# A change to a kernel

A Trainium2 kernel in Tile for eight cores. Each change is traced through the code before it is run; then its result is given, and at the end why.

## The inputs

From the reference program:

~~~python
D_MODEL = 1024
BATCH = 1
SEQ = 1024
DEPTH = 2
N_META = 16
CONV_WIDTH = 4
NORM_EPS = 1e-6
RG_WIDTH = 2 * D_MODEL
RG_BLOCK = 256
RG_BLOCKS = RG_WIDTH // RG_BLOCK
RG_C = 8.0
DN_HEAD_DIM = 128
DN_QK_HEADS = D_MODEL // DN_HEAD_DIM
DN_V_HEADS = 2 * DN_QK_HEADS
DN_QK_WIDTH = DN_QK_HEADS * DN_HEAD_DIM
DN_V_WIDTH = DN_V_HEADS * DN_HEAD_DIM
DN_CONV_CH = 2 * DN_QK_WIDTH + DN_V_WIDTH
DN_PROJ = DN_CONV_CH + DN_V_WIDTH + 4 * DN_V_HEADS
CHUNK = 64
N_A_LAYERS = (DEPTH + 1) // 2
N_B_LAYERS = DEPTH // 2
kernel_name = "hybrid_rglru_gdn_meta_encoder"
_drawn_inputs = setup_float32
def setup_float32(seed: int = 0) -> dict:
    key = jax.random.key(0)
    ks = jax.random.split(key, 16)
    nrm = jax.random.normal
    f32 = jnp.float32
    a0 = jax.random.uniform(ks[8], (N_A_LAYERS, 2, RG_WIDTH), f32, 0.9, 0.999)
    dt = jax.random.uniform(ks[13], (N_B_LAYERS, 2, DN_V_HEADS), f32, 0.001, 0.1)
    return {
        "x": nrm(ks[0], (BATCH, SEQ, D_MODEL), f32),
        "meta_tokens": nrm(ks[1], (N_META, D_MODEL), f32),
        "norm_w": 1.0 + 0.1 * nrm(ks[2], (DEPTH, 2, D_MODEL), f32),
        "rg_w_in": nrm(ks[3], (N_A_LAYERS, D_MODEL, 2 * RG_WIDTH), f32) * D_MODEL ** -0.5,
        "rg_conv_w": nrm(ks[4], (N_A_LAYERS, CONV_WIDTH, RG_WIDTH), f32) * CONV_WIDTH ** -0.5,
        "rg_conv_b": 0.01 * nrm(ks[5], (N_A_LAYERS, RG_WIDTH), f32),
        "rg_gate_w": nrm(ks[6], (N_A_LAYERS, 2, 2, RG_BLOCKS, RG_BLOCK, RG_BLOCK), f32) * RG_BLOCK ** -0.5,
        "rg_gate_b": 0.1 * nrm(ks[7], (N_A_LAYERS, 2, 2, RG_BLOCKS, RG_BLOCK), f32),
        "rg_lambda": jnp.log(a0) - jnp.log1p(-a0),
        "rg_w_out": nrm(ks[9], (N_A_LAYERS, RG_WIDTH, D_MODEL), f32) * RG_WIDTH ** -0.5,
        "dn_w_in": nrm(ks[10], (N_B_LAYERS, D_MODEL, DN_PROJ), f32) * D_MODEL ** -0.5,
        "dn_conv_w": nrm(ks[11], (N_B_LAYERS, CONV_WIDTH, DN_CONV_CH), f32) * CONV_WIDTH ** -0.5,
        "dn_a_log": jnp.log(jax.random.uniform(ks[12], (N_B_LAYERS, 2, DN_V_HEADS), f32, 1.0, 16.0)),
        "dn_dt_bias": jnp.log(jnp.expm1(dt)),
        "dn_norm_w": 1.0 + 0.1 * nrm(ks[14], (N_B_LAYERS, DN_HEAD_DIM), f32),
        "dn_w_out": nrm(ks[15], (N_B_LAYERS, DN_V_WIDTH, D_MODEL), f32) * DN_V_WIDTH ** -0.5,
    }
def setup_float32(seed=0):
    import zlib
    import numpy as np
    out = dict(_drawn_inputs(seed))
    spreads = {}
    factors = {}
    for name, (base, spread) in spreads.items():
        noise = np.random.default_rng([zlib.crc32(name.encode()), seed]).standard_normal(out[name].shape)
        drawn = base * np.exp(spread * noise) if base else spread * noise
        out[name] = __import__('jax').numpy.asarray(drawn.astype(out[name].dtype))
    for name, factor in factors.items():
        out[name] = (out[name] * factor).astype(out[name].dtype)
    return out
def setup_inputs():
    return {k: jnp.asarray(v).astype(jnp.bfloat16) for k, v in setup_float32(0).items()}
~~~

## The kernel

This version passes the check below. Parts that the changes do not touch are left out, as marked.

~~~python
from concourse import mybir, bass
from concourse.kernels.custom_comms.mesh import tile_mesh_alltoall_device
BF = mybir.dt.bfloat16
F32 = mybir.dt.float32
A = mybir.AluOpType
AF = mybir.ActivationFunctionType
G8 = [list(range(8))]
R8 = ("core_a", "core_b", "hbm")
EPS = 1e-6
T = 1040
TOKCH = [(0, 400), (400, 384), (784, 256)]
def input_shard_spec():
    return {
        "rg_conv_w": (None, None, R8),
        "rg_conv_b": (None, R8),
        "rg_gate_w": (None, None, None, R8, None, None),
        "rg_gate_b": (None, None, None, R8, None),
        "rg_lambda": (None, None, R8),
        "dn_a_log": (None, None, R8),
        "dn_dt_bias": (None, None, R8),
    }
def bc(ap, n, axis):
    ap = ap.unsqueeze(axis)
    shape = list(ap.shape)
    shape[axis] = n
    return ap.broadcast_to(shape)
class Act:
    TABLED = (AF.Exp, AF.Ln, AF.Tanh, AF.Silu, AF.Sqrt)
    def __init__(self, tc):
        self.tc, self.s = tc, tc.nc.scalar
        self.seen, self.fence = [], None
        self.info = mybir.DependencyInfo(mybir.DependencyClass.NoSync, mybir.DependencyReason.DATA)
    def phase(self, name):
        f = self.s.preload_act_table_set(name)
        for i in self.seen + ([self.fence] if self.fence is not None else []):
            self.tc.add_manual_dep(f.ins, i.ins.name, self.info, reason="activation phase")
        self.seen, self.fence = [], f
    def activation(self, out, in_, func, **kw):
        i = self.s.activation(out, in_, func, **kw)
        if func in self.TABLED:
            if self.fence is not None:
                self.tc.add_manual_dep(i.ins, self.fence.ins.name, self.info, reason="activation phase")
            self.seen.append(i)
        return i
    def __getattr__(self, n):
        return getattr(self.s, n)
LNEXP, TANHEXP, SQRT, SILU = "natural_log_exp_and_others", "exp_and_others", "sqrt_and_others", "silu_and_others"
def kernel(tc, ins, outs):
    nc = tc.nc
    V, P, PE, SY = nc.vector, nc.gpsimd, nc.tensor, nc.sync
    S = Act(tc)
# ... lines 52 to 56 left out
    def exchange2(os_, is_, **pattern):
        with tc.collective(replica_groups=G8, shared_outs=os_, sems=2) as cc:
            inc = [cc.remote_dma_broadcast_einops(o, i, remote_sem=s_, **pattern) for o, i, s_ in zip(os_, is_, cc.sems)]
            for o, n, s_ in zip(os_, inc, cc.sems):
                cc.wait_inc(s_, n, acquire=[o])
    from contextlib import ExitStack
    es = ExitStack()
    with es:
        cst = es.enter_context(tc.sbuf_pool(name="cst", bufs=1))
        def ctile(shape, dt, name):
            return cst.tile(shape, dt, name=name)
# ... lines 68 to 80 left out
        def wtile(shape, dt, name):
            return pw_.tile(shape, dt, name=name)
# ... lines 83 to 88 left out
        wo1 = pwo.tile([128, 8, 2, 1024], BF, name="wo1")
        hT = pwo.tile([128, 8, 130], BF, name="hT")
        oA = [pwo.tile([128, 8, 130], BF, name=f"oA{c}") for c in range(2)]
        ot = [pwo.tile([128, 8, 130], BF, name=f"ot{c}") for c in range(2)]
# ... lines 93 to 95 left out
        w1 = pa.tile([128, 8, 512], BF, name="w1")
        gw = pa.tile([128, 2, 2, 2, 256], BF, name="gw")
        xo = pa.tile([128, 1024], BF, name="xo")
        mo = pa.tile([2, 1024], BF, name="mo")
        prow = pa.tile([54, 128], BF, name="prow")
        prow2 = pa.tile([17, 128], BF, name="prow2")
        xT = pa.tile([128, 8, T], BF, name="xT")
        xb = pa.tile([128, 2, T + 3], BF, name="xb")
        zs = pa.tile([128, 2, T], BF, name="zs")
        xc = pa.tile([128, 2, T], BF, name="xc")
        rsx = pa.tile([128, T], F32, name="rsx")
        px = esx.enter_context(tc.sbuf_pool(name="px", bufs=1))
        xin = [px.tile([128, 4, 1024], BF, name=f"xin{i}") for i in range(2)]
        xm = px.tile([16, 1024], BF, name="xm")
# ... lines 110 to 159 left out
        def sel(o, i, pat, base, cm, op=A.is_ge, fill=0.0):
            P.affine_select(out=o, in_=i, pattern=pat, compare_op=op, fill=fill, base=base, channel_multiplier=cm)
# ... lines 162 to 207 left out
        def mmA(name):
            return psA.tile([128, 512], F32, name=name, tag="mm", bufs=5)
        def col(i):
            return pc[:, i:i + 1]
        with tc.psum_pool(name="psT", bufs=1) as psT:
            def params():
                pT = psT.tile([128, 8, 128], BF, name="pT", tag="tp", bufs=3)
                PE.transpose(pT[:, 0, 0:54], prow[:], ident[0:54, 0:54])
                V.tensor_copy(pc[:, 0:54], pT[:, 0, 0:54])
            def fold(h):
                for k in range(8):
                    V.tensor_scalar(w1[:, k, 256 * h:256 * h + 256], w1[:, k, 256 * h:256 * h + 256], col(o_nw + k), None, A.mult)
            sqx = px.tile([128, 8, 400], BF, name="sqx")
            groups = ((0, 1, 2, 3), (4, 5, 6), (7, 8))
            for gi, (g0, gn) in enumerate(TOKCH):
                for t in groups[gi]:
# ... lines 224 to 227 left out
                    pT = psT.tile([128, 8, 128], BF, name="pT", tag="tp", bufs=3)
# ... lines 229 to 245 left out
            pT = psT.tile([128, 8, 128], BF, name="pT", tag="tp", bufs=3)
            PE.transpose(pT[:, 0, 0:17], prow2[:], ident[0:17, 0:17])
            V.tensor_copy(pc[:, 54:71], pT[:, 0, 0:17])
            pT = psT.tile([128, 8, 128], BF, name="pT", tag="tp", bufs=3)
# ... lines 250 to 252 left out
            pT = psT.tile([128, 8, 128], BF, name="pT", tag="tp", bufs=3)
# ... lines 254 to 258 left out
        with tc.sbuf_pool(name="sA", bufs=1, reuse_waits="tile") as sA, tc.sbuf_pool(name="wkA", bufs=2, reuse_waits="tile") as wkA:
            dgA = sA.tile([128, 2, 4, 128], BF, name="dgA")
# ... lines 261 to 263 left out
            hgb = sA.tile([128, 8], F32, name="hgb")
            V.tensor_scalar(hgb[:], pc[:, o_gb:o_gb + 8], 0.5, None, A.mult)
            lam = pc[:, o_lam:o_lam + 4]
            sp = sA.tile([128, 4, 4], F32, name="sp")
# ... lines 268 to 271 left out
            V.tensor_scalar(sp[:, 2, :], sp[:, 0, :], 0.0, None, A.max)
            V.tensor_tensor(sp[:, 3, :], sp[:, 1, :], sp[:, 2, :], A.add)
            csh = sA.tile([128, 4], F32, name="csh")
            cs1 = sA.tile([128, 4], F32, name="cs1")
# ... lines 276 to 278 left out
            P.memset(xb[:, :, T + 1:T + 3], 0.0)
            def proj(m, evac):
                for (t0, n) in TOKCH:
                    pp = mmA("pp")
                    for k in range(8):
                        PE.matmul(pp[:, 0:n], lhsT=w1[:, k, 128 * m:128 * m + 128], rhs=xT[:, k, t0:t0 + n], start=(k == 0), stop=(k == 7))
                    evac(pp, t0, n)
            for c in range(2):
                proj(c, lambda pp, t0, n: V.tensor_tensor(xb[:, c, 1 + t0:1 + t0 + n], pp[:, 0:n], rsx[:, t0:t0 + n], A.mult))
            for k in range(8):
                P.tensor_scalar(wB[:, k, 0:768], wB[:, k, 0:768], col(o_nw + 16 + k), None, A.mult)
            V.tensor_tensor(wab[:], wab[:], bc(pc[:, o_nw + 16:o_nw + 24], 8, 2), A.mult)
            S.phase(TANHEXP)
            for c in range(2):
                for (t0, n) in TOKCH:
# ... lines 294 to 298 left out
                    else:
                        V.tensor_scalar(xc[:, c, t0:t0 + n], pp[:, 0:n], col(o_cb + c), None, A.add)
            def zev(c):
                def f(pp, t0, n):
                    V.tensor_tensor(zs[:, c, t0:t0 + n], pp[:, 0:n], rsx[:, t0:t0 + n], A.mult)
                return f
            pend, hlast = {}, []
            def gates(c, d):
                tr = wkA.tile([128, T], F32, name="tr", tag="f32", bufs=6)
                ti = wkA.tile([128, T], BF, name="ti", bufs=4)
                for g, dst in ((0, tr), (1, ti)):
# ... lines 310 to 315 left out
                    if g == 0:
                        av = wkA.tile([128, T], F32, name="av", tag="f32", bufs=6)
                        a2 = wkA.tile([128, T], F32, name="a2", tag="f32", bufs=6)
# ... lines 319 to 321 left out
                        V.tensor_scalar(a2[:], a2[:], -1.0, None, A.max)
                V.tensor_scalar(ti[:], ti[:], 1.0, None, A.add)
                V.tensor_tensor(ti[:], ti[:], xc[:, c, :], A.mult)
                pend[c, d] = (av, a2, ti)
            def zproj(c):
                proj(2 + c, zev(c))
            def zgate(c):
                tz = wkA.tile([128, T], BF, name="tz", bufs=1)
                S.activation(tz[:], zs[:, c], AF.Tanh, scale=0.5)
                V.tensor_scalar(tz[:], tz[:], 1.0, None, A.add)
                V.tensor_tensor(zs[:, c], tz[:], zs[:, c], A.mult)
            def roots(c):
                for d in range(2):
                    av, a2, ti = pend[c, d]
                    sq = wkA.tile([128, T], BF, name="sq")
                    S.activation(sq[:], a2[:], AF.Sqrt, bias=one1[:])
                    V.tensor_tensor(ti[:], ti[:], sq[:], A.mult)
                    pend[c, d] = (av, ti)
            def scans(c):
                hh = []
                for d in range(2):
                    av, ti = pend[c, d]
                    h = wkA.tile([128, T], BF, name=f"h{d}")
                    if d == 0:
                        V.tensor_tensor_scan(h[:], av[:], ti[:], 0.0, A.mult, A.add)
                    else:
                        V.tensor_tensor_scan(h[:, ::-1], av[:, ::-1], ti[:, ::-1], 0.0, A.mult, A.add)
                    hh.append(h)
                hlast[:] = hh
                hs = wkA.tile([128, T], BF, name="hs", bufs=1)
                V.tensor_tensor(hs[:], hh[0][:], hh[1][:], A.add)
                V.tensor_tensor(oA[c][:, :, 0:2], hs[:, 0:16].rearrange("p (r t) -> p r t", t=2), zs[:, c, 0:16].rearrange("p (r t) -> p r t", t=2), A.mult)
                V.tensor_tensor(oA[c][:, :, 2:130], hs[:, 16:].rearrange("p (r t) -> p r t", t=128), zs[:, c, 16:].rearrange("p (r t) -> p r t", t=128), A.mult)
# ... lines 355 to 375 left out
        def warm(psum, rhs, n, behind=None):
            for _ in range(n):
                m = PE.matmul(psum, lhsT=ones[:], rhs=rhs, start=True, stop=True)
                if behind is not None:
                    tc.add_manual_dep(m.ins, behind.ins.name, S.info, reason="order")
        with tc.sbuf_pool(name="sM", bufs=1) as sM:
            pwm = mmA("pwm")
            h1 = sM.tile([128, 8, 130], F32, name="h1")
            py = [psM.tile([128, 512], F32, name=f"py{b}") for b in range(3)]
            def pyv(m):
                return py[m // 3][:, (m % 3) * 130:(m % 3) * 130 + 130]
            for c in range(2):
                if c == 1:
                    warm(pwm[:], hlast[0][:, 0:512], 18, behind)
                for m in range(8):
                    for r in range(8):
                        behind = PE.matmul(pyv(m), lhsT=wo1[:, r, c, 128 * m:128 * m + 128], rhs=ot[c][:, r, :], start=(c == 0 and r == 0 and m % 3 == 0), stop=(c == 1 and r == 7), skip_group_check=True)
            w1q = sM.tile([128, 8], F32, name="w1q")
            V.tensor_scalar(w1q[:], pc[:, o_nw + 8:o_nw + 16], 0.25, None, A.mult)
            grp = [(0, 3), (3, 3), (6, 2)]
            sqy = sM.tile([128, 8, 130], BF, name="sqy")
            yw = sM.tile([128, 8, 130], BF, name="yw")
# ... lines 398 to 404 left out
            rs = sM.tile([128, 2, 130], F32, name="rs")
            rsb = sM.tile([128, 130], BF, name="rsb")
            S.activation(rs[:, 0, :], pss[:, 0:130], AF.Ln, scale=1.0 / 1024, bias=epsb[:])
            S.activation(rsb[:], rs[:, 0, :], AF.Exp, scale=-0.5)
            sq1 = sM.tile([128, 8, 130], BF, name="sq1")
            pss2 = mmA("pss2")
            for q in range(2):
                k4 = slice(4 * q, 4 * q + 4)
                V.tensor_tensor(yw[:, k4], yw[:, k4], bc(rsb[:], 4, 1), A.mult)
                V.tensor_tensor(h1[:, k4], yw[:, k4], hT[:, k4], A.add)
                S.activation(sq1[:, k4], h1[:, k4], AF.Square)
                for m in range(4 * q, 4 * q + 4):
# ... lines 417 to 420 left out
            for q in range(2):
                k4 = slice(4 * q, 4 * q + 4)
                y2 = sM.tile([128, 4, 130], BF, name=f"y2_{q}")
# ... lines 424 to 442 left out
        R = {}
        ready = set()
        done = set()
        NPS = {"ps": 6, "pq": 2}
        def ps(name, tag="ps"):
            return psD.tile([128, 4, 128], F32, name=name, tag=tag, bufs=NPS[tag])
        def psl(name, tag="ps"):
            return psD.tile([128, 512], F32, name=name, tag=tag, bufs=NPS[tag])
        def tr(p, i, src, C):
            K = src.shape[0]
            PE.matmul(p[0:C, i, 0:K], lhsT=src, rhs=ident[0:K, 0:K], start=True, stop=True)
        def w(name, tag, bufs):
            return wD.tile([128, 4, 128], BF, name=name, tag=tag, bufs=bufs)
        cps = {}
        def cpt(c):
            if c not in cps:
                cps[c] = sB.tile([128, T + 3], BF, name="cp", bufs=2)
                V.memset(cps[c][:, 0:1], 0.0)
                V.memset(cps[c][:, T + 1:T + 3], 0.0)
            return cps[c]
        agm = sB.tile([128, 8, 8, 2], BF, name="agm")
# ... lines 464 to 466 left out
        def agk(k, r0, r1):
            return ag[k // 4][:, r0:r1, k % 4, 2:130]
        SEG = ((None, 0, 16), (0, 16, 512), (4, 528, 512))
        wcol = (128, 0, 256, 384, 512, 640)
        def bproj(c, si):
            r, t0, n = SEG[si]
            pp = psl("pp", "pq")
            for k in range(8):
                rhs = agm[:, k, :] if r is None else agk(k, r, r + 4)
                PE.matmul(pp[:, 0:n], lhsT=wB[:, k, wcol[c]:wcol[c] + 128], rhs=rhs, start=(k == 0), stop=(k == 7))
            if c >= 4:
                (S.copy if si == 1 else V.tensor_copy)(zb[:, c - 4, t0 - 16:t0 - 16 + n], pp[:, 0:n])
            elif c >= 2:
                V.tensor_copy(cpt(c)[:, 1 + t0:1 + t0 + n], pp[:, 0:n])
            else:
                S.copy(cpt(c)[:, 1 + t0:1 + t0 + n], pp[:, 0:n])
        def bconv(c, t0, n):
# ... lines 484 to 487 left out
            if c == 0:
                ek = sB.tile([128, 400], F32, name="ek", bufs=2)
# ... lines 490 to 497 left out
        def kproj(q):
            for si in range(3):
                r, t0, n = SEG[si]
                for k in range(4 * q, 4 * q + 4):
                    rhs = agm[:, k, :] if r is None else agk(k, r, r + 4)
                    PE.matmul(kpp[si][:, 0:n], lhsT=wB[:, k, 128:256], rhs=rhs, start=(k == 0), stop=(k == 7))
                if q == 1:
                    S.copy(cpt(0)[:, 1 + t0:1 + t0 + n], kpp[si][:, 0:n])
        pab = psl("pab")[:, 0:72].rearrange("p (t e) -> p t e", e=8)
        for q in range(2):
            for t in (1, 2, 3, 4, 5, 6, 7, 8, 0):
                n = 16 if t == 0 else 128
                for k in range(4 * q, 4 * q + 4):
                    lhs = agm[:, k, :] if t == 0 else ag[q][:, t - 1, k % 4, 2:130]
                    PE.matmul(pab[0:n, t, :], lhsT=lhs, rhs=wab[:, k, :], start=(t == 1 and k == 0), stop=(k == 7), skip_group_check=True)
            kproj(q)
        for (t0, n) in TOKCH:
            bconv(0, t0, n)
        ab = sB.tile([128, 9, 8], F32, name="ab")
# ... lines 517 to 519 left out
        sp = sB.tile([128, 4, 9, 4], F32, name="spB")
        V.tensor_tensor(sp[:, 0], ab[:, :, 0:4], bc(albf[:, 4:8], 9, 1), A.add)
        V.tensor_scalar(sp[:, 1], sp[:, 0], -1.0, None, A.mult)
        V.tensor_tensor(sp[:, 1], sp[:, 1], sp[:, 0], A.min)
        S.activation(sp[:, 1], sp[:, 1], AF.Exp)
        S.activation(sp[:, 1], sp[:, 1], AF.Ln, bias=one1[:])
        V.tensor_scalar(sp[:, 0], sp[:, 0], 0.0, None, A.max)
        V.tensor_tensor(sp[:, 0], sp[:, 0], sp[:, 1], A.add)
        ea = sB.tile([128, 4], F32, name="ea")
        S.activation(ea[:], albf[:, 0:4], AF.Exp)
# ... lines 530 to 536 left out
        V.tensor_scalar(sp[:, 2], sp[:, 2], 0.0, None, A.max)
        V.tensor_tensor(sp[:, 3], sp[:, 3], sp[:, 2], A.add)
        pg = psl("pg")[:, 0:180].rearrange("p (i e) -> p i e", e=36)
        ggf = gg[:].rearrange("p c d -> p (c d)")
# ... lines 541 to 543 left out
        sc = sB.tile([128, 2, 9, 4], F32, name="sc")
# ... lines 545 to 552 left out
        ic8 = sD.tile([128, 8], BF, name="ic8")
        V.tensor_reduce(ic8[:], ident[:].rearrange("p (n b) -> p b n", b=8), mybir.AxisListType.X, A.max)
        ic16 = sD.tile([128, 16], BF, name="ic16")
        V.tensor_reduce(ic16[:], ident[:].rearrange("p (n b) -> p b n", b=16), mybir.AxisListType.X, A.max)
        hmk = sD.tile([128, 3, 2], F32, name="hmk")
        for lv, b in ((0, 16), (1, 32), (2, 64)):
            V.tensor_reduce(hmk[:, lv, 0:1], bd[b // 2].rearrange("p (n b) -> p n b", b=b)[:, :, 0:b // 2], mybir.AxisListType.XY, A.max)
            V.tensor_scalar(hmk[:, lv, 1:2], hmk[:, lv, 0:1], -1.0, 1.0, A.mult, A.add)
        Yx = [sD.tile([128, 4, 128], BF, name=f"Yx{i}") for i in range(4)]
        for y in Yx:
            P.tensor_copy(y[:], bc(ident[:], 4, 1))
        Pz = sD.tile([16, 2, 16], BF, name="Pz")
        P.memset(Pz[:], 0.0)
        def geom(c):
            if c == 0:
                return 16, slice(0, 16), 1, 2
            return 128, slice(16 + 128 * (c - 1), 16 + 128 * c), 2, 4
        def dhb(t, C, c, nd):
            return bc(t[0:C, c, 0:nd], 128, 2)
        def l2norm(i):
            for (t0, n) in TOKCH:
                tt = slice(t0, t0 + n)
                sqk = sB.tile([128, 400], BF, name="sqk", bufs=2)
                rk = sB.tile([128, 400], BF, name="rk", bufs=2)
                ln = sB.tile([128, 400], F32, name="ln", bufs=2)
# ... lines 578 to 587 left out
        def decay(c):
# ... lines 589 to 591 left out
            Dt = sD.tile([128, 4, 128], BF, name=f"QK{c}")
            r["QK"] = Dt
            def gc_row(p, dh, **kw):
                PE.matmul(p[0:C, dh, 0:C], lhsT=bc(gg[0:C, c, dh], C, 1), rhs=um[0:C, dh // 2, 0:C], **kw)
            if c > 0:
# ... lines 597 to 599 left out
                qd = sD.tile([128, 4, 128], BF, name=f"qd{c}")
# ... lines 601 to 608 left out
        def front(c):
# ... lines 610 to 614 left out
            kk = wD.tile([128, 128], BF, name="kk", bufs=2)
            S.copy(kk[0:C, 0:C], pk[0:C, 0, 0:C])
            Pm = w("Pm", "Pm", 8) if c else wD.tile([16, 2, 16], BF, name="Pm0", bufs=1)
# ... lines 618 to 628 left out
            tokk = wD.tile([128, 128], BF, name="tokk", bufs=9)
            S.copy(tokk[0:C], pt[0:C, 0])
            r["tokk"] = tokk
            kt = sD.tile([128, 4, 128], BF, name=f"kt{c}")
            r["kt"] = kt
            r["PO"] = []
        def offdiag(c):
            r = R[c]
            for m in (mo16, mo32, mo64, mo128):
                PO = w("PO", "PO", 32)
                E = P if m is mo128 or m is mo64 else V
                E.tensor_tensor(PO[:], r["Pm"][:], bc(m[:], 4, 1), A.mult)
                r["PO"].append(PO)
            ke = r["ke"] = r["Pm"]
            P.tensor_tensor(ke[:], bc(r["tokk"][:], 4, 1), dhb(kes, 128, c, 4), A.mult)
        def ktail(c):
            C, tk, ndir, nd = geom(c)
            r = R[c]
            P.tensor_tensor(r["kt"][0:C, 0:nd, :], bc(r["tokk"][0:C, :], nd, 1), dhb(kts, C, c, nd), A.mult)
        def qside(c):
            C, tk, ndir, nd = geom(c)
            r = R[c]
            pk = ps("pk", "pq")
            PE.matmul(pk[:, 0, :], lhsT=kq[:, 0, tk], rhs=kq[:, 1, tk], start=True, stop=True)
            kqs = wD.tile([128, 128], BF, name="kqs", bufs=2)
            S.copy(kqs[:], pk[:, 0, :])
            V.tensor_tensor(r["QK"][:], r["QK"][:], bc(kqs[:], 4, 1), A.mult)
            P.tensor_tensor(r["qd"][:], r["qd"][:], bc(kq[:, 1, tk], 4, 1), A.mult)
        def vtok(c):
            C, tk, ndir, nd = geom(c)
            pt = ps("pt", "pq")
            for i in range(2):
                tr(pt, i, vv[:, i, tk], C)
            if c == 0:
                tokv = sD.tile([128, 2, 128], BF, name="tokv0")[:]
            else:
                tokv = vv[:, :, tk]
            S.copy(tokv[0:C], pt[0:C, 0:2])
            R.setdefault(c, {})["tokv"] = tokv
        def project(cs):
            for c in cs:
                for si in range(3):
                    if c >= 4 and si == 0:
                        continue
                    bproj(c, si)
                    yield
                if c < 4:
                    for (t0, n) in TOKCH:
                        bconv(c, t0, n)
                        yield
        def vstage():
            yield from project((1, 2, 3))
            S.phase(SILU)
            for h in range(2):
                S.activation(vv[:, h], vv[:, h], AF.Silu)
            S.activation(kq[:, 1], kq[:, 1], AF.Silu)
            ktail(0)
            yield
            for c in ALL:
                vtok(c)
                yield
# ... lines 690 to 693 left out
                wo2[r0 + r] = (v, r, n)
        def load_wo2():
            for r0, (v, r, n) in wo2.items():
                if r == 0:
                    SY.dma_start(out=v, in_=ins["dn_w_out"][0][256 * r0:256 * (r0 + n), :].rearrange("(r c p) n -> p r c n", p=128, c=2))
        def qstage():
            yield from project((4, 5))
            load_wo2()
            for h in range(2):
                S.activation(zb[:, h], zb[:, h], AF.Silu)
                V.tensor_scalar(zb[:, h], zb[:, h], col(o_dn), None, A.mult)
            S.phase(LNEXP)
            yield
            yield from l2norm(1)
            for c in (4, 5, 3, 6, 2, 7, 1, 8):
                while "Pm" not in R[c]:
                    yield
                qside(c)
                yield
        def prep0():
            uc = None
            for it in range(15):
                pu = psD.tile([128, 32, 16], F32, name="pu", tag="ps", bufs=6)
                for dh in range(2):
                    PE.matmul(pu[0:16, dh, :], lhsT=Pz[0:16, dh, 0:16], rhs=ic16[0:16, :] if uc is None else uc[:, dh, :], start=True, stop=True)
                uc = wD.tile([16, 2, 16], BF, name="uc0", bufs=2)
                V.tensor_tensor(uc[:], pu[0:16, 0:2, :], bc(ic16[0:16, :], 2, 1), A.add)
                yield
            pt = ps("pt")
            for h in range(2):
                tr(pt, h, uc[:, h, :], 16)
            X0 = sD.tile([128, 2, 16], BF, name="X0")
            S.copy(X0[0:16], pt[0:16, 0:2, 0:16])
            R[0]["X"] = X0
            ready.add(0)
        def prep(pi, full):
            nf = len(full)
            units = [(c, 2 * d + h) for d in range(2) for c in full for h in range(2)]
            nu = len(units)
            uc = None
            for it in range(7):
                pu = psD.tile([128, 64, 8], F32, name="pu", tag="ps", bufs=6)
                for u, (c, dh) in enumerate(units):
                    PE.matmul(pu[:, u, :], lhsT=R[c]["Pd"][:, dh, :], rhs=ic8[:] if uc is None else uc[:, u, :], start=True, stop=True)
                uc = wD.tile([128, 8, 8], BF, name="uc", tag="uc", bufs=9)
                V.tensor_tensor(uc[:], pu[:, 0:nu, :], bc(ic8[:], nu, 1), A.add)
                if it % 2:
                    yield
            b = 8
            U = uc
            UT = {}
            def ux(ci, dh):
                return (dh // 2) * 2 * nf + 2 * ci + dh % 2
            def expT():
                for ci, c in enumerate(full):
                    ue = w("ue", "ue", 4)
                    for d in range(2):
                        V.tensor_tensor(ue[:, 2 * d:2 * d + 2].rearrange("p u (n b) -> p u n b", b=b), bc(U[:, ux(ci, 2 * d):ux(ci, 2 * d) + 2, :], 128 // b, 2), bc(bd[b].rearrange("p (n b) -> p n b", b=b), 2, 1), A.mult)
                    pt = ps("pt")
                    for dh in range(4):
                        tr(pt, dh, ue[:, dh, :], 128)
                    ut = w("ut", "ut", 8)
                    S.copy(ut[:], pt[:])
                    UT[c] = ut
                    yield
            yield from expT()
            for lv in range(3):
                Un = wD.tile([128, 8, 2 * b], BF, name=f"un{lv}", bufs=3)
                npc = nf
                for c0 in range(0, len(full), npc):
                    def yx(ci, dh):
                        return (dh // 2) * 2 * npc + 2 * (ci - c0) + dh % 2
                    def v3(t):
                        return t[:, 0:npc * 4 * b].rearrange("p (u e) -> p u e", e=b)
                    py_ = psl("py_")
                    pyv_ = v3(py_)
                    for ci in range(c0, c0 + npc):
                        for dh in range(4):
                            PE.matmul(pyv_[:, yx(ci, dh), :], lhsT=R[full[ci]]["PO"][lv][:, dh, :], rhs=U[:, ux(ci, dh), :], start=True, stop=True)
                    Y = wD.tile([128, 256], BF, name="Y", tag="Y", bufs=3)
                    Yv = v3(Y)
                    S.copy(Yv, pyv_)
                    yield
                    pz = psl("pz")
                    pzv = v3(pz)
                    for ci in range(c0, c0 + npc):
                        for dh in range(4):
                            PE.matmul(pzv[:, yx(ci, dh), :], lhsT=UT[full[ci]][:, dh, :], rhs=Yv[:, yx(ci, dh), :], start=True, stop=True)
                    for d in range(2):
                        uu = slice(ux(c0, 2 * d), ux(c0, 2 * d) + 2 * npc)
                        yy = slice(2 * npc * d, 2 * npc * d + 2 * npc)
                        zo, uo = (slice(0, b), slice(b, 2 * b)) if d == 0 else (slice(b, 2 * b), slice(0, b))
                        V.scalar_tensor_tensor(Un[:, uu, zo], U[:, uu, :], hmk[:, lv, d:d + 1], pzv[:, yy, :], A.mult, A.add)
                        V.tensor_scalar(Un[:, uu, uo], U[:, uu, :], hmk[:, lv, 1 - d:2 - d], None, A.mult)
                    yield
                U = Un
                b *= 2
                yield from expT()
            for ci, c in enumerate(full):
                r = R[c]
                p_ = ps("py3")
                for dh in range(4):
                    PE.matmul(p_[:, dh, 0:64], lhsT=r["PO"][3][:, dh, :], rhs=U[:, ux(ci, dh), :], start=True, stop=True)
                y = r["Yx"] = Yx[(2 * pi + ci) % 4]
                for d in range(2):
                    hf = slice(64 * d, 64 * d + 64)
                    V.tensor_tensor(y[:, 2 * d:2 * d + 2, hf], p_[:, 2 * d:2 * d + 2, 0:64], bc(ident[:, hf], 2, 1), A.add)
            yield
            for ci, c in enumerate(full):
                r = R[c]
                pX = ps("px")
                for dh in range(4):
                    PE.matmul(pX[:, dh, :], lhsT=r["Yx"][:, dh, :], rhs=UT[c][:, dh, :], start=True, stop=True)
                X = sD.tile([128, 4, 128], BF, name=f"X{c}")
                S.copy(X[:], pX[:])
                r["X"] = X
            yield
            for ci, c in enumerate(full):
                r = R[c]
                pw = ps("pw")
                for dh in range(4):
                    PE.matmul(pw[:, dh, :], lhsT=r["ke"][:, dh, :], rhs=r["X"][:, dh, :], start=True, stop=True)
                wT = sD.tile([128, 4, 128], BF, name=f"wT{c}")
                (S.copy if ci else V.tensor_copy)(wT[:], pw[:])
                r["wT"] = wT
                ktail(c)
                ready.add(c)
            yield
        chain_tag = ["ps"]
        def chain(d, h):
            order = list(range(0, 9)) if d == 0 else list(range(8, 0, -1))
            Sc = None
            dh = 2 * d + h
            for c in order:
                while c not in ready or "tokv" not in R[c]:
                    yield
                r = R[c]
                C = r["C"]
                r["S", dh] = Sc
                pv = psl("pv", chain_tag[-1])
                PE.matmul(pv[0:C, 0:128], lhsT=r["X"][0:C, dh, 0:C], rhs=r["tokv"][0:C, h, :], start=True, stop=Sc is None)
                if Sc is not None:
                    PE.matmul(pv[0:C, 0:128], lhsT=r["wT"][:, dh, 0:C], rhs=Sc[:], start=False, stop=True)
                vn = sD.tile([128, 128], BF, name=f"vn{c}_{dh}")
                S.copy(vn[0:C], pv[0:C, 0:128])
                r["vn", dh] = vn
                yield
                if c == order[-1]:
                    done.add((c, dh))
                    return
                pS = psl("pS", chain_tag[-1])
                Sn = sD.tile([128, 128], BF, name=f"S{c}_{dh}")
                PE.matmul(pS[:, 0:128], lhsT=r["kt"][0:C, dh, :], rhs=vn[0:C], start=True, stop=True)
                if Sc is None:
                    V.tensor_copy(Sn[:], pS[:, 0:128])
                else:
                    V.scalar_tensor_tensor(Sn[:], Sc[:], gt[:, c, dh:dh + 1], pS[:, 0:128], A.mult, A.add)
                Sc = Sn
                done.add((c, dh))
                yield
        ofl = {}
        pf_ = []
        def outp(h):
            for gi, cs in enumerate(((3, 4, 5, 6), (1, 2, 7, 8))):
                while not all((c, 2 * d + h) in done for c in cs for d in range(2)):
                    yield
                po = ps("po")
                for i, c in enumerate(cs):
                    r = R[c]
                    ops = []
                    for d in range(2):
                        dh = 2 * d + h
                        if r["S", dh] is not None:
                            ops.append((r["S", dh][:], r["qd"][:, dh, :]))
                        ops.append((r["vn", dh][:], r["QK"][:, dh, :]))
                    for k, (l, rr) in enumerate(ops):
                        PE.matmul(po[:, i, :], lhsT=l, rhs=rr, start=(k == 0), stop=(k == len(ops) - 1))
                def pick(t):
                    return t[:, h, 256:768] if gi == 0 else t[:, h, :].rearrange("p (g t) -> p g t", t=256)[:, ::3]
                def shape(t):
                    t = t[:].rearrange("p c t -> p (c t)")
                    return t if gi == 0 else t.rearrange("p (g t) -> p g t", t=256)
                s = sD.tile([128, 4, 128], BF, name="osq", bufs=2)
                S.activation(s[:], po[:], AF.Square)
                of = sD.tile([128, 4, 128], BF, name="of", bufs=2)
                V.tensor_tensor(shape(of), shape(po), pick(zb), A.mult)
                yield
                pn = ps("pn")
                PE.matmul(pn[:], lhsT=ones[:], rhs=s[:], start=True, stop=True)
                ro = sD.tile([128, 4, 128], F32, name="ro", bufs=1)
                S.activation(ro[:], pn[:], AF.Ln, scale=1.0 / 128, bias=epsb[:])
                rb = sD.tile([128, 4, 128], BF, name="rb", bufs=1)
                S.activation(rb[:], ro[:], AF.Exp, scale=-0.5)
                V.tensor_tensor(pick(oT), shape(of), shape(rb), A.mult)
                yield
            ofl[h] = sB.tile([128, T + 3], BF, name="cp", bufs=2)[:, 0:1024].rearrange("p (r t) -> p r t", t=128)
            tile_mesh_alltoall_device(tc, ofl[h], oT[:, h].rearrange("p (r t) -> p r t", t=128), replica_groups=G8)
            yield
            if h == 0:
                pf_.extend([psl("pf0"), psl("pf1")])
            for q in range(2):
                for r in range(8):
                    PE.matmul(pf_[q][:], lhsT=ofl[h][:, r, :], rhs=wo2[r][0][:, wo2[r][1], h, 512 * q:512 * q + 512], start=(h == 0 and r == 0), stop=(h == 1 and r == 7))
                    if r % 2 and h == 0:
                        yield
        oT = kq[:, :, 16:T]
        PAIRS = [(1, 8), (2, 7), (3, 6), (4, 5)]
        ALL = [0] + [c for p in PAIRS for c in p]
        def run(gens, until=None):
            gens = list(gens)
            while gens and not (until is not None and until not in gens):
                for g in list(gens):
                    try:
                        next(g)
                    except StopIteration:
                        gens = [x for x in gens if x is not g]
            return gens
        def seq(*gs):
            for g in gs:
                yield from g
        vs = vstage()
        def with_proj(cs, f, n=1):
            for c in cs:
                f(c)
                for _ in range(n):
                    next(vs)
        for _ in l2norm(0):
            pass
        def stream(pi):
            for c in PAIRS[pi]:
                decay(c)
                yield
            for c in PAIRS[pi]:
                front(c)
                yield
            for c in PAIRS[pi]:
                offdiag(c)
            if pi == 0:
                decay(0)
                front(0)
            yield from prep(pi, PAIRS[pi])
        def after(n, g):
            for _ in range(n):
                yield
            yield from g
        last = after(9, stream(3))
        qs = qstage()
        rest = run([stream(0), after(3, stream(1)), after(6, stream(2)), last, vs, after(6, prep0())], until=vs)
        rest = run(rest + [chain(0, 0), chain(1, 0), after(8, chain(0, 1)), after(8, chain(1, 1)), qs], until=last)
        chain_tag.append("ps")
        rest = run(rest + [outp(0), outp(1)], until=qs)
        run(rest)
        esW.close()
        with tc.sbuf_pool(name="sF", bufs=1, reuse_waits="tile") as sF:
            psF = psD
            ss = sF.tile([128, 4], F32, name="ss")
            jk = sF.tile([128, 2, 512], BF, name="jk")
            for q in range(2):
                S.activation(jk[:, q], pf_[q][:], AF.Square, accum_out=ss[:, q:q + 1])
            V.tensor_tensor(ss[:, 2:3], ss[:, 0:1], ss[:, 1:2], A.add)
            S.activation(ss[:, 2:3], ss[:, 2:3], AF.Ln, scale=1.0 / 1024, bias=epsb[:])
            S.activation(ss[:, 3:4], ss[:, 2:3], AF.Exp, scale=-0.5)
            ft = sF.tile([128, 2, 512], F32, name="ft")
            fos = [sF.tile([128, 512], BF, name=f"fo{q}") for q in range(2)]
            cq = [slice(512 * q, 512 * q + 512) for q in range(2)]
            V.scalar_tensor_tensor(ft[:, 0], pf_[0][:], ss[:, 3:4], nw3[:, cq[0]], A.mult, A.mult)
            fo_i = V.tensor_tensor(fos[0][:], ft[:, 0], h1t[:, cq[0]], A.add)
            i = V.scalar_tensor_tensor(ft[:, 1], pf_[1][:], ss[:, 3:4], nw3[:, cq[1]], A.mult, A.mult)
            tc.add_manual_dep(i.ins, fo_i.ins.name, S.info, reason="order")
            V.tensor_tensor(fos[1][:], ft[:, 1], h1t[:, cq[1]], A.add)
            fas = [sF.tile([128, 8, 512], BF, name=f"fa{q}") for q in range(2)]
            exchange2([a[:] for a in fas], [f[:] for f in fos], repeat="R p f -> S p R f")
            for q in range(2):
                c = slice(512 * q, 512 * q + 512)
                SY.dma_start(out=out[0].rearrange("(r p) d -> p r d", p=128)[:, :, c], in_=fas[q][:])
        psD_.close()
        esw.close()
~~~

## The check

Each version is built for the chip and then run in the instruction-level simulator with its race detector on. The run must end, and the outputs must be finite and agree with the reference within bounds. A version can fail by a data race, a semaphore race, a deadlock, NaN or inf, wrong values, a read of memory that it has not written, or a refusal by the build. The simulator fills memory that was never written with NaN and refuses most reads of bytes that still belong to an earlier tile. Tile gives a tile its slot at its first write; tiles of one tag take their slots in the order in which the code first writes them, while other ready work may be reordered; a deadlock over slots is found when the kernel is built. The race detector takes semaphore waits and drains, with what follows from them, as order. Queue order serves between TensorE's matmuls and transposes, except in the row-tile case below; on another engine it does not order a compute instruction's write after an earlier compute instruction's read, whatever the distance. It also counts as data races, when nothing orders them, two engines on one PSUM bank and 32-partition quadrant, reads included; two matmuls from different row tiles of one tiling mode into one bank and quadrant; and two Pool instructions in which different Q7 cores both read or both write the same 16 partitions, the cores being counted from each operand's start partition. A wait on an engine's compute instruction covers its earlier compute instructions. Most reads of SBUF or PSUM bytes last written under another tensor's name are refused, padding included.

## Change 1, to the kernel above

~~~diff
--- before.py
+++ after.py
@@ -891,11 +891,14 @@
             yield
             if h == 0:
                 pf_.extend([psl("pf0"), psl("pf1")])
+            while h == 1 and "proj" not in done:
+                yield
             for q in range(2):
                 for r in range(8):
                     PE.matmul(pf_[q][:], lhsT=ofl[h][:, r, :], rhs=wo2[r][0][:, wo2[r][1], h, 512 * q:512 * q + 512], start=(h == 0 and r == 0), stop=(h == 1 and r == 7))
                     if r % 2 and h == 0:
                         yield
+            done.add("proj")
         oT = kq[:, :, 16:T]
         PAIRS = [(1, 8), (2, 7), (3, 6), (4, 5)]
         ALL = [0] + [c for p in PAIRS for c in p]
@@ -939,7 +942,7 @@
         last = after(9, stream(3))
         qs = qstage()
         rest = run([stream(0), after(3, stream(1)), after(6, stream(2)), last, vs, after(6, prep0())], until=vs)
-        rest = run(rest + [chain(0, 0), chain(1, 0), after(8, chain(0, 1)), after(8, chain(1, 1)), qs], until=last)
+        rest = run(rest + [chain(0, 0), chain(1, 0), chain(0, 1), chain(1, 1), qs], until=last)
         chain_tag.append("ps")
         rest = run(rest + [outp(0), outp(1)], until=qs)
         run(rest)
~~~

### Trace

1. The diff, in order.
 - `outp`: a new `while h == 1 and "proj" not in done: yield` stands before the 16 projection matmuls into `pf_[0]` and `pf_[1]` (PSUM tag "ps", 6 slots).
 - `outp`: `done.add("proj")` follows those matmuls. It adds a string to a Python set that otherwise holds `(c, dh)` tuples.
 - Second `run`: `chain(0, 1)` and `chain(1, 1)` lose `after(8, ...)`, so their `pv`/`pS` (tag "ps"), `vn{c}_{dh}` and `S{c}_{dh}` are traced 8 rounds earlier.

2. Can the new wait spin for ever while the program is traced? `outp(0)` never enters it, because `h == 1` is false. It runs q=0, r=0..7 with yields at r=1,3,5,7, then q=1 likewise: 8 yields. Its next resume adds "proj" and ends. `outp(1)` stands later in the list and sees the string in that same round. Both are in `gens` of one `run`, and leftovers pass through `rest` to `run(rest)`. The spin is finite.

3. Is the wait needed, and does it suffice? With the chains in lockstep both heads satisfy `all(... in done ...)` in one round. `outp(0)` and `outp(1)` then trace their all-to-alls in one round. In the next, `outp(0)` makes `pf0`, `pf1` and issues r=0,1 of q=0, and `outp(1)` resumes right behind. Without the guard its 16 matmuls would land there, `pf_[1]` receiving h=1 before its `start=(h == 0 and r == 0)` matmul, which would later overwrite those sums. With the guard, bank q gets h=0 r=0 (start), r=1..7, then h=1 r=0..7 (stop at 7). `pf_` is filled before `outp(1)` indexes it. Both accumulations are whole.

4. Does `done` remain sound for other readers? They test tuples such as `(3, 1)`; a string equals none of them. The second add by `outp(1)` changes nothing.

5. Do earlier h=1 chains read something not yet traced? Each chunk waits for `c not in ready or "tokv" not in R[c]`. `ready.add(c)` follows X, wT and `ktail(c)`; for c=0, `prep0` adds it after X0, and `ktail(0)` is in `vstage`, finished before this run. At c=0, d=0, h=1: dh=1, `Sc` None, X0[0:16,1], kt[0:16,1], both written. Middle, c=4: `Sc` is the same generator's previous `Sn`. Last, c=8: only `vn` is made, then return. The d=1 chain covers 8..1 similarly. Decay values come from partly omitted lines, but h=0 chains read the same tiles at those rounds. This closes.

6. Does `outp(1)` now overtake `qside`? It reads QK and qd at dh=1,3 and writes `oT[:, 1]`, which is kq[:, 1], read by `qside` as `rhs=kq[:, 1, tk]`. The h=0 chains' round count does not depend on h=1, so `outp(0)` keeps its rounds against `qs`. `outp(1)` now passes each group in `outp(0)`'s round, after it. Group 0 writes 256:768, exactly chunks 3..6; their `qside` calls had to precede `outp(0)`'s QK reads, and `qside` handles both heads at once. For group 1 the chain needs 17 or so rounds at least, and `qside(1)`, `qside(8)` again serve both heads with one call. zb is finished for both heads before any `qside`. No premature read.

7. Slots of tag "ps": can six jam? Each `pu`, `pv`, `pS`, `po`, `pn` is made, written and read between two yields, so its last reader is traced before the next tile of the tag. Only `pf0` and `pf1` persist, leaving four. More chain tiles delay others without forming a cycle.

8. Tags inside `outp`: `osq` and `of` live across one yield, one each per generator: two held, bufs 2. In h0, h1, h0, h1 order the third pair comes after the first pair's readers. `ro` and `rb` with bufs=1 are made and consumed in one step. No cycle.

9. Tag "cp", bufs 2: cps[0..3], then ofl[0] and ofl[1] replace cps[2] and cps[3], whose convolutions lie in finished `vstage`. ofl[0] is still first on every core, so both collectives keep their order. They are now traced back to back; oT[:, 0] and oT[:, 1] and the two destinations are disjoint. The helper's semaphores are not printed; the earlier code placed no dependence between collective 1 and projection 0 either.

10. The riskiest new access is `outp(1)`'s matmul into `pf_[1]` during `outp(0)`'s group, closed by the `"proj" not in done` loop; the write over kq[:, 1] is closed by step 6. No fault remains, so a pass is expected, with slight doubt over the adjacent collectives.

Verdict before the run: it passes the check (chance of passing: 93 in 100).

### Result

The version passed the check.

## Why change 1 passed

A near version read memory that it had not written, or went out of bounds:

~~~text
concourse.bass_interp.WorkerFailure: Worker process crashed during simulation: 1 (exit code 1), 2 (exit code 1), 3 (exit code 1), 4 (exit code 1), 5 (exit code 1), 6 (exit code 1), 7 (exit code 1), 8 (exit code 1)
Worker 1 raised RuntimeError: Attempt to read data for psum tensor pf1_3578 (id: 352) accessed memory that's potentially conflicting with
- pv_3504 (line 450, id: 346)
(The other workers' errors are in this exception's `raised`, and on stderr.)
~~~

From that version to this one:

~~~diff
--- before.py
+++ after.py
@@ -892,4 +892,6 @@
             if h == 0:
                 pf_.extend([psl("pf0"), psl("pf1")])
+            while h == 1 and "proj" not in done:
+                yield
             for q in range(2):
                 for r in range(8):
@@ -897,4 +899,5 @@
                     if r % 2 and h == 0:
                         yield
+            done.add("proj")
         oT = kq[:, :, 16:T]
         PAIRS = [(1, 8), (2, 7), (3, 6), (4, 5)]
~~~

The version holds because the head 1 projection cannot be traced before the head 0 projection. With `after(8, ...)` gone, all four chains advance together. Both `outp` generators therefore pass `while not all(...)` and the all-to-all in the same rounds. `outp(0)` issues `pf_[0]` r=0 and r=1 and yields; `outp(1)` resumes next.

The new `while h == 1 and "proj" not in done: yield` holds it until `outp(0)` has traced all 16 matmuls and run `done.add("proj")`. So each bank opens with `start=(h == 0 and r == 0)`, and head 1 adds afterwards.

The near version lacks only these lines. There `outp(1)` issues all its matmuls at once, and the first write to `pf_[1]` has `start=False`. An accumulating matmul reads its destination, and that slot of tag "ps" still held the bytes of `pv`. The message names exactly this: a read for `pf1` conflicting with `pv`. `pf_[0]` had already had its start matmul, which fits the complaint being about `pf1`.

In the kernel before the change, `after(8, chain(0, 1))` and `after(8, chain(1, 1))` kept `outp(1)` behind.

The deciding rule comes from the Trainium skill's PSUM page: an accumulation group whose first matmul lacks the start flag adds to what the bank holds wherever an earlier matmul left the `has_written` bit set. The refusal itself is the simulator's, shown by the message.

On a chip. No chip run of this version is shown, and a pass in the simulator leaves that open.

The trace in hindsight. The forecast was right. Step 3 decided it: it placed the head 1 matmuls between r=1 and r=2 of `outp(0)`, and saw `pf_[1]` written before its start matmul. It followed the damage only to a later overwrite; the near run stopped earlier, at the accumulating read. Step 2 rightly shows that the guard ends after 8 yields and one more resume. In step 6, "their `qside` calls had to precede `outp(0)`'s QK reads" states a need that no printed wait enforces; the rest there leans on unchanged head 0 rounds. Step 5 leans on left-out decay lines, and step 9 on an unprinted helper. The pass settles, for the simulator, the doubt about the two adjacent all-to-alls.

To carry over. When a delay between generators that share a PSUM accumulation is removed, replay the round-robin order and check, for each bank separately, that the matmul carrying `start=True` is still traced before any other writer of that bank.
